# Re-timed background generators: the wait in the GLA output normalisation, and paired probability transposes in the attention heads

A Trainium2 kernel in Tile, reviewed for correctness before it was run.

## The reference

~~~python
import jax, jax.numpy as jnp
from jax import lax
import numpy as np
D_MODEL = 2048
BATCH = 1
SEQ = 256
DEPTH = 2
NORM_EPS = 1e-6
MIX_WIDTH = D_MODEL
CONV_CH = MIX_WIDTH // 2
CONV_K = 3
GLA_HEADS = 4
GLA_DV = (MIX_WIDTH // 2) // GLA_HEADS
GLA_DK = GLA_DV // 2
GLA_GATE_RANK = 16
GLA_GATE_TEMP = 16.0
GLA_CHUNK = 64
ATTN_HEADS = 16
ATTN_HEAD_DIM = D_MODEL // ATTN_HEADS
DILATED_GROUPS = ((128, 1), (512, 4), (2048, 16))
ATTN_BLOCK = 128
D_FF = 4 * D_MODEL
N_EVEN = (DEPTH + 1) // 2
N_ODD = DEPTH // 2
IN_SIZES = (CONV_CH, CONV_CH, CONV_CH, GLA_HEADS * GLA_DK, GLA_HEADS * GLA_DK,
            GLA_HEADS * GLA_DV, GLA_HEADS * GLA_DV, GLA_GATE_RANK)
IN_OFFSETS = tuple(int(v) for v in np.cumsum(IN_SIZES)[:-1])
IN_COLS = sum(IN_SIZES)
kernel_name = "hybrid_conv_gla_dilated_trunk"
def rmsnorm(x, g):
    xf = x.astype(jnp.float32)
    xf = xf * lax.rsqrt(jnp.mean(xf * xf, axis=-1, keepdims=True) + NORM_EPS)
    return (xf * g.astype(jnp.float32)).astype(x.dtype)
def causal_short_conv(u, w):
    return lax.conv_general_dilated(
        u, w[:, None, :], window_strides=(1,), padding=[(CONV_K - 1, 0)],
        dimension_numbers=('NWC', 'WIO', 'NWC'), feature_group_count=u.shape[-1])
def gla_chunked(q, k, v, log_a):
    b, t, h, dk = q.shape
    dv = v.shape[-1]
    n = t // GLA_CHUNK
    def chunks(a):
        return a.astype(jnp.float32).reshape(b, n, GLA_CHUNK, h, a.shape[-1]).transpose(1, 0, 3, 2, 4)
    qc, kc, vc = chunks(q), chunks(k), chunks(v)
    gc = jnp.cumsum(chunks(log_a), axis=3)
    causal = jnp.tril(jnp.ones((GLA_CHUNK, GLA_CHUNK), dtype=bool))
    def step(state, inp):
        qi, ki, vi, gi = inp
        o_inter = jnp.einsum('bhck,bhkv->bhcv', qi * jnp.exp(gi), state)
        rel = gi[:, :, :, None, :] - gi[:, :, None, :, :]
        decay = jnp.exp(jnp.where(causal[:, :, None], rel, -jnp.inf))
        scores = jnp.einsum('bhik,bhijk,bhjk->bhij', qi, decay, ki)
        o_intra = jnp.einsum('bhij,bhjv->bhiv', scores, vi)
        g_last = gi[:, :, -1]
        k_dec = ki * jnp.exp(g_last[:, :, None] - gi)
        state = jnp.exp(g_last)[..., None] * state + jnp.einsum('bhjk,bhjv->bhkv', k_dec, vi)
        return state, o_inter + o_intra
    s0 = jnp.zeros((b, h, dk, dv), jnp.float32)
    _, o = lax.scan(step, s0, (qc, kc, vc, gc))
    return o.transpose(1, 0, 3, 2, 4).reshape(b, t, h, dv).astype(q.dtype)
def conv_gla_mixer(h, w_in, conv_w, w_gate2, b_gate, gla_norm_g, w_out):
    b, t, _ = h.shape
    a_b, a_c, a_x, q, k, v, r, g_low = jnp.split(h @ w_in, IN_OFFSETS, axis=-1)
    y_conv = a_b * causal_short_conv(a_c * a_x, conv_w)
    q = q.reshape(b, t, GLA_HEADS, GLA_DK) * (GLA_DK ** -0.5)
    k = k.reshape(b, t, GLA_HEADS, GLA_DK)
    v = v.reshape(b, t, GLA_HEADS, GLA_DV)
    log_a = jax.nn.log_sigmoid((g_low @ w_gate2 + b_gate).astype(jnp.float32)) / GLA_GATE_TEMP
    o = gla_chunked(q, k, v, log_a.reshape(b, t, GLA_HEADS, GLA_DK))
    o = rmsnorm(o, gla_norm_g) * jax.nn.silu(r.reshape(b, t, GLA_HEADS, GLA_DV))
    y = jnp.concatenate([y_conv, o.reshape(b, t, GLA_HEADS * GLA_DV)], axis=-1)
    return y @ w_out
def dilated_branch(q, k, v, slopes, window, dilation):
    b, t, h, dh = q.shape
    steps = window // dilation
    assert steps <= ATTN_BLOCK
    span = dilation * ATTN_BLOCK
    tp = -(-t // span) * span
    n_sub = tp // dilation
    nb = n_sub // ATTN_BLOCK
    def blocks(a):
        a = jnp.pad(a, ((0, 0), (0, tp - t), (0, 0), (0, 0)))
        a = a.reshape(b, n_sub, dilation, h, dh).transpose(0, 2, 3, 1, 4)
        return a.reshape(b, dilation, h, nb, ATTN_BLOCK, dh)
    def with_prev(a):
        prev = jnp.pad(a, ((0, 0), (0, 0), (0, 0), (1, 0), (0, 0), (0, 0)))[:, :, :, :-1]
        return jnp.concatenate([prev, a], axis=4)
    qb = blocks(q)
    kw, vw = with_prev(blocks(k)), with_prev(blocks(v))
    s = jnp.einsum('brhnqc,brhnkc->brhnqk', qb, kw).astype(jnp.float32) * (dh ** -0.5)
    qi = jnp.arange(ATTN_BLOCK)[:, None]
    ki = jnp.arange(2 * ATTN_BLOCK)[None, :]
    diff = ATTN_BLOCK + qi - ki
    band = (diff >= 0) & (diff <= steps)
    after_start = (jnp.arange(nb)[:, None, None] > 0) | (ki[None] >= ATTN_BLOCK)
    mask = band[None] & after_start
    alibi = -slopes[:, None, None] * (dilation * diff).astype(jnp.float32)[None]
    s = jnp.where(mask[None, None, None], s + alibi[None, None, :, None], -jnp.inf)
    m = jnp.max(s, axis=-1, keepdims=True)
    p = jnp.exp(s - m)
    z = jnp.sum(p, axis=-1, keepdims=True)
    o = jnp.einsum('brhnqk,brhnkc->brhnqc', p, vw.astype(jnp.float32)) / z
    lse = (m + jnp.log(z))[..., 0]
    o = o.reshape(b, dilation, h, n_sub, dh).transpose(0, 3, 1, 2, 4).reshape(b, tp, h, dh)[:, :t]
    lse = lse.reshape(b, dilation, h, n_sub).transpose(0, 3, 1, 2).reshape(b, tp, h)[:, :t]
    return o, lse
def dilated_attention(h, w_qkv, w_o):
    b, t, _ = h.shape
    qkv = (h @ w_qkv).reshape(b, t, 3, ATTN_HEADS, ATTN_HEAD_DIM)
    q, k, v = qkv[:, :, 0], qkv[:, :, 1], qkv[:, :, 2]
    slopes = jnp.exp2(-8.0 * jnp.arange(1, ATTN_HEADS + 1, dtype=jnp.float32) / ATTN_HEADS)
    outs, lses = zip(*[dilated_branch(q, k, v, slopes, win, dil) for win, dil in DILATED_GROUPS])
    wts = jax.nn.softmax(jnp.stack(lses), axis=0)
    o = jnp.sum(wts[..., None] * jnp.stack(outs), axis=0)
    return o.reshape(b, t, D_MODEL).astype(h.dtype) @ w_o
def squared_relu_mlp(h, w1, w2):
    return jnp.square(jax.nn.relu(h @ w1)) @ w2
def setup_inputs(seed: int = 0) -> dict:
    key = jax.random.key(seed)
    ks = jax.random.split(key, 14)
    nrm = jax.random.normal
    f32 = jnp.float32
    return {
        'x': nrm(ks[0], (BATCH, SEQ, D_MODEL), f32),
        'norm_mix_g': 1.0 + 0.01 * nrm(ks[1], (DEPTH, D_MODEL), f32),
        'norm_mlp_g': 1.0 + 0.01 * nrm(ks[2], (DEPTH, D_MODEL), f32),
        'final_norm_g': 1.0 + 0.01 * nrm(ks[3], (D_MODEL,), f32),
        'hyb_w_in': nrm(ks[4], (N_EVEN, D_MODEL, IN_COLS), f32) * D_MODEL ** -0.5,
        'conv_w': nrm(ks[5], (N_EVEN, CONV_K, CONV_CH), f32) * CONV_K ** -0.5,
        'gla_w_gate2': nrm(ks[6], (N_EVEN, GLA_GATE_RANK, GLA_HEADS * GLA_DK), f32) * GLA_GATE_RANK ** -0.5,
        'gla_b_gate': 0.01 * nrm(ks[7], (N_EVEN, GLA_HEADS * GLA_DK), f32),
        'gla_norm_g': 1.0 + 0.01 * nrm(ks[8], (N_EVEN, GLA_DV), f32),
        'hyb_w_out': nrm(ks[9], (N_EVEN, MIX_WIDTH, D_MODEL), f32) * MIX_WIDTH ** -0.5,
        'attn_w_qkv': nrm(ks[10], (N_ODD, D_MODEL, 3 * D_MODEL), f32) * D_MODEL ** -0.5,
        'attn_w_o': nrm(ks[11], (N_ODD, D_MODEL, D_MODEL), f32) * D_MODEL ** -0.5,
        'mlp_w1': nrm(ks[12], (DEPTH, D_MODEL, D_FF), f32) * D_MODEL ** -0.5,
        'mlp_w2': nrm(ks[13], (DEPTH, D_FF, D_MODEL), f32) * D_FF ** -0.5,
    }
def reference(x, norm_mix_g, norm_mlp_g, final_norm_g, hyb_w_in, conv_w, gla_w_gate2,
              gla_b_gate, gla_norm_g, hyb_w_out, attn_w_qkv, attn_w_o, mlp_w1, mlp_w2):
    for layer in range(DEPTH):
        h = rmsnorm(x, norm_mix_g[layer])
        if layer % 2 == 0:
            e = layer // 2
            mix = conv_gla_mixer(h, hyb_w_in[e], conv_w[e], gla_w_gate2[e], gla_b_gate[e],
                                 gla_norm_g[e], hyb_w_out[e])
        else:
            o = layer // 2
            mix = dilated_attention(h, attn_w_qkv[o], attn_w_o[o])
        x = x + mix
        x = x + squared_relu_mlp(rmsnorm(x, norm_mlp_g[layer]), mlp_w1[layer], mlp_w2[layer])
    return rmsnorm(x, final_norm_g)
_first_inputs = setup_inputs
def setup_inputs(seed=0):
    import zlib
    import numpy as np
    out = dict(_first_inputs(seed))
    spreads = {}
    factors = {'norm_mix_g': 4.007,
     'norm_mlp_g': 5.315,
     'final_norm_g': 5.878,
     'gla_b_gate': 8.0,
     'gla_norm_g': 8.0}
    for name, (base, spread) in spreads.items():
        noise = np.random.default_rng([zlib.crc32(name.encode()), seed]).standard_normal(out[name].shape)
        drawn = base * np.exp(spread * noise) if base else spread * noise
        out[name] = __import__('jax').numpy.asarray(drawn.astype(out[name].dtype))
    for name, factor in factors.items():
        out[name] = (out[name] * factor).astype(out[name].dtype)
    return out
_narrow_inputs = setup_inputs
def setup_inputs(seed=0):
    out = dict(_narrow_inputs(seed))
    wider = {'norm_mlp_g': 6.67, 'final_norm_g': 6.63, 'gla_b_gate': 9.14, 'gla_norm_g': 12.0}
    for name, times in wider.items():
        mean = out[name].mean()
        out[name] = (mean + times * (out[name] - mean)).astype(out[name].dtype)
    return out
_drawn_inputs = setup_inputs
def setup_inputs(seed=0):
    import zlib
    import numpy as np
    out = dict(_drawn_inputs(seed))
    spreads = {}
    factors = {}
    for name, (base, spread) in spreads.items():
        noise = np.random.default_rng([zlib.crc32(name.encode()), seed]).standard_normal(out[name].shape)
        drawn = base * np.exp(spread * noise) if base else spread * noise
        out[name] = __import__('jax').numpy.asarray(drawn.astype(out[name].dtype))
    for name, factor in factors.items():
        out[name] = (out[name] * factor).astype(out[name].dtype)
    return out
~~~

## The kernel before

This version passed the check below.

~~~python
import math
from collections import deque
from contextlib import ExitStack
import numpy as np
import concourse.bass as bass
import concourse.tile as tile
from concourse import mybir
from concourse._compat import with_exitstack
F32 = mybir.dt.float32
F32R = mybir.dt.float32r
U8 = mybir.dt.uint8
AF = mybir.ActivationFunctionType
OP = mybir.AluOpType
AX = mybir.AxisListType
P = 128
T = 256
D = 2048
NK = D // P
HEADS = 16
DH = 128
GH = 4
DK = 128
DV = 256
CONV = 1024
DFF = 8192
NCHUNK = 4
EPS = 1e-6
C_MIX0, C_MLP0, C_MIX1, C_MLP1, C_FIN = 0, 16, 32, 48, 64
C_CONV = 80
C_GLA = 104
N_VEC = 106
class Group:
    def __init__(self, src, first, n, kind, rhs, evac, korder=None):
        self.src, self.first, self.n, self.kind = src, first, n, kind
        self.rhs, self.evac, self.korder = rhs, evac, korder
        self.ps = {}
@with_exitstack
def trunk_kernel(ctx: ExitStack, tc, xin, vecs, w_in, w_gate, w_gate2, w_out, w_qkv, w_o, w1, w2, w2f,
                 cmat, dlmat, masks, out):
    nc = tc.nc
    pe, dve, act, pool = nc.tensor, nc.vector, nc.scalar, nc.gpsimd
    PSUM = bass.MemoryType.PSUM
    small = ctx.enter_context(tc.tile_pool(name="small", bufs=1))
    const = ctx.enter_context(tc.tile_pool(name="const", bufs=1))
    wts = ctx.enter_context(tc.tile_pool(name="wts", bufs=1))
    tmp = ctx.enter_context(tc.tile_pool(name="tmp", bufs=2))
    psum = ctx.enter_context(tc.tile_pool(name="psum", bufs=8, space=PSUM))
    ctx.enter_context(tc.manual_schedule())
    RAW, WB, LA, WARM = 4, 5, 4, 5
    def bank(name):
        return psum.tile([P, 512], F32, tag="ps", name=name)
    vec = small.tile([P, N_VEC], F32, name="vec")
    cm = small.tile([P, 2, P], F32, name="cm")
    ident, cums = cm[:, 0, :], cm[:, 1, :]
    ones = small.tile([P, 1], F32, name="ones")
    small.tile([P, 88], F32, name="fill")
    x = const.tile([P, NK, T], F32, name="x")
    gpool = tc.alloc_tile_pool(name="gla", bufs=1)
    msk = gpool.tile([P, 8, P], U8, name="msk")
    wg2 = gpool.tile([64, 512], F32, name="wg2")
    ap_, gl = {}, {"ended": 0}
    def end_gla():
        while bg:
            advance()
        gpool.release()
        ap_["p"] = ctx.enter_context(tc.tile_pool(name="att", bufs=2, reuse_waits="tile"))
        ap_["p"].tile([P, 16], F32, bufs=1, name="fill3")
        ap_["pT"] = [ap_["p"].tile([P, 2, 512], F32R, bufs=1, name=f"pT{i}") for i in range(2)]
        for t in ap_["pT"]:
            pool.memset(t[:, :, 384:].bitcast(F32), 0.0)
        ap_["dl"] = ap_["p"].tile([P, 2, 384], F32, bufs=1, name="dl")
        act.dma_start(ap_["dl"], dlmat)
    act.dma_start(vec, vecs)
    dve.memset(ones, 1.0)
    act.activation(tmp.tile([P, 8], F32, tag="rv", name="first")[:, :1], ones, AF.Copy)
    busy = tmp.tile([P, T], F32, tag="sqp", bufs=1, name="busy")
    pool.memset(busy, 0.0)
    pool.memset(wg2[:32, :], 0.0)
    wg3 = [const.tile([P, 4, P], F32R, tag=f"ys{4 + i}", name=f"wg3{i}") for i in range(4)]
    for t in wg3:
        pool.memset(t.bitcast(F32), 0.0)
    p = bank("warm")
    for _ in range(WARM):
        pe.matmul(p[:, :T], lhsT=busy[:, :P], rhs=busy, start=True, stop=True)
    steps = []
    def add(g):
        for i in range(g.n):
            steps.append((g, i))
    raws, his, los = {}, {}, {}
    def parts(s):
        return (slice(0, 512), slice(512, 1024)) if s == 0 else (slice(0, 1024),)
    def load(s):
        g, i = steps[s]
        if g.kind == "h":
            raws[s] = wts.tile([P, 1024], F32, tag="raw", bufs=RAW, name=f"raw{s}")
            nc.sync.dma_start(raws[s][:, :256], g.src)
            return
        raws[s] = wts.tile([P, 1024], F32, tag="raw", bufs=RAW, name=f"raw{s}")
        for c in parts(s):
            nc.sync.dma_start(raws[s][:, c], g.src[g.first + i, :, c])
    def place(s):
        return slice(0, 1024) if steps[s][0].kind == "b" else slice(16, 1040)
    def split_high(s):
        if steps[s][0].kind == "h":
            r = raws[s][:, :256].rearrange("p (k c) -> p k c", c=16)
            for q in range(4):
                act.activation(wg3[q][:, :, :16], r[:, 4 * q:4 * q + 4, :], AF.Copy)
            his[s] = None
            return
        his[s] = wts.tile([P, 1088], F32R, tag="wh", bufs=WB, name=f"wh{s}")[:, place(s)]
        for c in parts(s):
            act.activation(his[s][:, c], raws[s][:, c], AF.Copy)
    def split_low(s):
        r = raws.pop(s)
        if steps[s][0].kind == "h":
            r = r[:, :256].rearrange("p (k c) -> p k c", c=16)
            for q in range(4):
                dve.tensor_tensor(wg3[q][:, :, 32:48], r[:, 4 * q:4 * q + 4, :],
                                  wg3[q][:, :, :16].bitcast(F32), op=OP.subtract)
            los[s] = None
            return
        los[s] = wts.tile([P, 1088], F32R, tag="wl", bufs=WB, name=f"wl{s}")[:, place(s)]
        for c in parts(s):
            dve.tensor_tensor(los[s][:, c], r[:, c], his[s][:, c].bitcast(F32), op=OP.subtract)
    def mm(out_, lhsT, rhs, start, stop):
        pe.matmul(out_, lhsT=lhsT, rhs=rhs, start=start, stop=stop, skip_group_check=True)
    def three(p, wh, wl, rhs, start, stop):
        hi, lo = rhs[:, :T], rhs[:, T:]
        mm(p, wh, hi, start, False)
        mm(p, wh, lo, False, False)
        mm(p, wl, hi, False, stop)
    def part_of(g, j):
        return g.ps[j // 2][:, (j % 2) * T:(j % 2 + 1) * T]
    def sub_a(g, i, j, wh, wl):
        if j // 2 not in g.ps:
            g.ps[j // 2] = bank(f"acc{j // 2}")
        p = part_of(g, j)
        for kk in range(2):
            n = 2 * i + kk
            c = slice(kk * 512 + j * P, kk * 512 + (j + 1) * P)
            three(p, wh[:, c], wl[:, c], g.rhs(n), n == 0 and j % 2 == 0, n == 15)
    def sub_b(g, i, j, wh, wl):
        tt, kk = divmod(j, 2)
        if tt not in g.ps:
            g.ps[tt] = bank(f"accv{tt}")
        p = g.ps[tt]
        n = 2 * i + kk
        a = g.rhs(n)
        hi, lo = a[:, tt * P:(tt + 1) * P], a[:, T + tt * P:T + (tt + 1) * P]
        c = slice(kk * 512, (kk + 1) * 512)
        mm(p, hi, wh[:, c], n == 0, False)
        mm(p, lo, wh[:, c], False, False)
        mm(p, hi, wl[:, c], False, n == 15)
    def sub_g(g, i, j, wh, wl):
        if 0 not in g.ps:
            g.ps[0] = bank("accg")
        p = g.ps[0]
        for kk in range(2 * j, 2 * j + 2):
            n = 8 * i + kk
            c = slice(kk * P, (kk + 1) * P)
            three(p[:, :T], wh[:, c], wl[:, c], g.rhs(n), n == 0, n == 15)
    def sub_h(g, i, j, wh, wl):
        if 0 not in g.ps:
            g.ps[0] = bank("accg")
        for n in range(4 * j, 4 * j + 4):
            mm(g.ps[0], wg3[n // 4][:, n % 4, :], g.rhs(n), n == 0, n == 15)
    bg = []
    clock = [0]
    def advance():
        clock[0] += 1
        for item in list(bg):
            if item[1] <= clock[0]:
                wait = next(item[0], None)
                if wait is None:
                    bg.remove(item)
                else:
                    item[1] = clock[0] + max(wait, 1)
                if wait != 0:
                    return
    def spawn(gen, after=1):
        bg.append([gen, clock[0] + after])
    xs = {}
    def scale_split(k, col):
        t = const.tile([P, 2 * T], F32R, tag=f"xs{k}", name=f"xs{k}")
        g_ = vec[:, col + k:col + k + 1]
        act.activation(t[:, :T], x[:, k, :], AF.Copy, scale=g_)
        dve.scalar_tensor_tensor(t[:, T:], x[:, k, :], g_, t[:, :T].bitcast(F32),
                                 op0=OP.mult, op1=OP.subtract)
        xs[k] = t
    ssq = {}
    def square_sum(k):
        if k == 0:
            ssq["a"] = const.tile([P, T], F32, tag="ssq", bufs=2, name="ssq")
            act.activation(ssq["a"], x[:, k, :], AF.Square)
            ssq["all"] = [ssq["a"]]
        else:
            sq = tmp.tile([P, T], F32, tag="sq", name="sq")
            act.activation(sq, x[:, k, :], AF.Square)
            dve.tensor_tensor(ssq["a"], ssq["a"], sq, op=OP.add)
    R = {}
    def rsqrt_cols(dst, src, scale, n):
        v = tmp.tile([P, 8], F32, tag="rv", name="rv")[:, :n]
        a = tmp.tile([P, 8], F32, tag="ra", name="ra")[:, :n]
        dve.tensor_scalar(v, src, scale, EPS, op0=OP.mult, op1=OP.add)
        act.activation(a, v, AF.Sqrt)
        dve.reciprocal(dst, a)
        dve.tensor_tensor(a, dst, dst, op=OP.mult)
        dve.tensor_tensor(a, a, v, op=OP.mult)
        dve.tensor_scalar(a, a, -0.5, 1.5, op0=OP.mult, op1=OP.add)
        dve.tensor_tensor(dst, dst, a, op=OP.mult)
    def norm_factor(last=False):
        p = bank("pss")
        for a in ssq["all"]:
            for tt in range(2):
                mm(p[:, tt:tt + 1], a[:, tt * P:(tt + 1) * P], ones, a is ssq["all"][0] and tt == 0,
                   a is ssq["all"][-1])
        if last:
            idle = bank("idle")
            for _ in range(5):
                pe.matmul(idle[:, :P], lhsT=ident, rhs=ident, start=True, stop=True)
        yield 1
        c = R["c"] = small.tile([P, 2], F32, tag="rc", bufs=2, name="rc")
        rsqrt_cols(c, p[:, :2], 1.0 / D, 2)
        yield 7
        p = bank("prb")
        for tt in range(2):
            pe.matmul(p[:, tt * P:(tt + 1) * P], lhsT=c[:, tt:tt + 1].to_broadcast([P, P]),
                      rhs=ident, start=True, stop=True)
        R["ps"] = p
        if last:
            return
        yield 1
        b = R["b"] = const.tile([P, T], F32, tag="rb", bufs=2, name="rb")
        act.activation(b, p[:, :T], AF.Copy)
        b2 = R["b2"] = const.tile([P, T], F32, tag="rb2", bufs=2, name="rb2")
        dve.tensor_tensor(b2, b, b, op=OP.mult)
        yield 1
    def grab(p, tag="u", bufs=4):
        u = tmp.tile([P, T], F32, tag=tag, bufs=bufs, name=tag)
        act.activation(u, p, AF.Copy)
        return u
    def split_into(t, v):
        act.activation(t[:, :T], v, AF.Copy)
        dve.tensor_tensor(t[:, T:], v, t[:, :T].bitcast(F32), op=OP.subtract)
    later = deque()
    def flush():
        while later:
            later.popleft()()
    def residual(k, p, col=None, last=False, mlp=False):
        if mlp:
            t = tmp.tile([P, T], F32, tag="t", bufs=3, name="t")
            dve.tensor_tensor(t, p, R["b2"], op=OP.mult)
            p = t
        dve.tensor_tensor(x[:, k, :], x[:, k, :], p, op=OP.add)
        if col is not None:
            def rest():
                if last:
                    if k % 2 == 0:
                        xf[k // 2] = const.tile([P, 2, T], F32, tag=f"xs{k // 2}", name=f"xf{k // 2}")
                    if k == NK - 1:
                        sq = tmp.tile([P, T], F32, tag="sq", name="sq")
                        act.activation(sq, x[:, k, :], AF.Square)
                        ssq["all"].append(sq)
                    else:
                        square_sum(k)
                    act.activation(xf[k // 2][:, k % 2, :], x[:, k, :], AF.Copy,
                                   scale=vec[:, col + k:col + k + 1])
                else:
                    scale_split(k, col)
                    square_sum(k)
                if k == NK - 1 and not last:
                    spawn(norm_factor(), 15)
            later.append(rest)
    ys = {}
    def y_tile(k):
        ys[k] = const.tile([P, 2 * T], F32R, tag=f"ys{k}", name=f"ys{k}")
        return ys[k]
    def evac_qk(pair):
        def f(j, p):
            if j == 0:
                gl["q", pair] = gpool.tile([P, 2, T], F32, tag="gq", bufs=2, name="gq")
                gl["k", pair] = gpool.tile([P, 2, T], F32, tag="gk", bufs=2, name="gk")
            u = grab(p) if pair == 0 else p
            def rest():
                if j < 2:
                    dve.scalar_tensor_tensor(gl["q", pair][:, j, :], u, DK ** -0.5, R["b"],
                                             op0=OP.mult, op1=OP.mult)
                else:
                    dve.tensor_tensor(gl["k", pair][:, j - 2, :], u, R["b"], op=OP.mult)
            if pair == 0:
                spawn(after_norm(rest))
            else:
                rest()
        return f
    def after_norm(f):
        while "b" not in R:
            yield 0
        f()
        yield 1
    def evac_v(store, i):
        def f(tt, p):
            if tt == 0:
                store[i] = gpool.tile([P, 2, 512], F32, tag="v", bufs=2, name="v")
            act.activation(store[i][:, tt, :], p, AF.Copy, scale=R["c"][:, tt:tt + 1])
        return f
    def evac_glow(j, p):
        t = tmp.tile([P, T], F32, tag="sqp", bufs=1, name="gt")
        act.activation(t[:64, :], p[:64, :T], AF.Copy)
        dve.tensor_tensor(t[:16, :], t[:16, :], p[:16, T:], op=OP.add)
        ga = gl["ga"] = gpool.tile([64, T], F32, tag="ga", bufs=1, name="ga")
        dve.memset(ga, 1.0)
        def rest():
            dve.tensor_tensor(ga[:16, :], t[:16, :], R["b"][:16, :], op=OP.mult)
            dve.tensor_tensor(ga[32:48, :], t[32:48, :], R["b"][32:48, :], op=OP.mult)
            spawn(gates(), 12)
        spawn(after_norm(rest), 2)
    def gates():
        la = gl["la"] = gpool.tile([P, 2, 512], F32, tag="la", bufs=1, name="la")
        ps = [bank("pz") for _ in range(2)]
        for tt in range(2):
            pe.matmul(ps[tt], lhsT=gl["ga"][:49, tt * P:(tt + 1) * P], rhs=wg2[:49, :],
                      start=True, stop=True)
        yield 3
        for tt in range(2):
            act.activation(la[:, tt, :], ps[tt], AF.Abs)
        act.activation(la, la, AF.Exp, scale=-1.0)
        act.activation(la, la, AF.Ln, bias=1.0)
        yield 1
        for tt in range(2):
            dve.scalar_tensor_tensor(la[:, tt, :], ps[tt], 0.0, la[:, tt, :], op0=OP.min,
                                     op1=OP.subtract)
        yield 9
        gl["ready"] = True
    def gla_pair(pair):
        while gl["ended"] < pair or "ready" not in gl:
            yield 0
        q, k = gl["q", pair], gl["k", pair]
        la = gl["la"]
        p = bank("pg")
        for h in range(2):
            for tt in range(2):
                c = (2 * pair + h) * P
                pe.matmul(p[:, h * T + tt * P:h * T + (tt + 1) * P], lhsT=la[:, tt, c:c + P],
                          rhs=cums, start=True, stop=True)
        yield 2
        G = gpool.tile([P, 2, T], F32, tag="G", name="G")
        act.activation(G.rearrange("p h t -> p (h t)"), p, AF.Copy)
        yield 2
        gs = gpool.tile([P, 2, 1], F32, tag="gs", name="gs")
        dve.tensor_tensor(gs, G[:, :, 63:64], G[:, :, 127:128], op=OP.add)
        AT = gpool.tile([P, 4, P], F32, tag="AT", name="AT")
        dve.memset(AT, 0.0)
        off = gpool.tile([P, 2, P], F32, tag="off", name="off")
        E, W, PS = {}, {}, {}
        def halves(t, b):
            v = t.rearrange("p h (n s b) -> p (h n) s b", s=2, b=b)
            return v[:, :, 0, :], v[:, :, 1, :]
        def expo(lv):
            b = 1 << lv
            e = E[lv] = gpool.tile([P, 2, T], F32, tag="E", bufs=2, name="E")
            if b <= 64:
                g0, g1 = halves(G, b)
                e0, e1 = halves(e, b)
                mid = g0[:, :, b - 1:b].to_broadcast([P, T // b, b])
                dve.tensor_tensor(e0, mid, g0, op=OP.subtract)
                if b < 64:
                    dve.tensor_tensor(e1, g1, mid, op=OP.subtract)
                else:
                    dve.tensor_copy(e1, g1)
        def exp(lv):
            e = E[lv]
            if lv < 7:
                act.activation(e, e, AF.Exp)
                return
            act.activation(e[:, :, 128:192], G[:, :, 128:192], AF.Exp)
            for h in range(2):
                g_, e_ = G[:, h, :], e[:, h, :]
                act.activation(e_[:, :64], g_[:, :64], AF.Exp, scale=-1.0, bias=gs[:, h, :])
                act.activation(e_[:, 64:128], g_[:, 64:128], AF.Exp, scale=-1.0,
                               bias=g_[:, 127:128])
                act.activation(e_[:, 192:], g_[:, 192:], AF.Exp, bias=g_[:, 191:192])
        def weigh(lv):
            b = 1 << lv
            w = W[lv] = gpool.tile([P, 2, T], F32, tag="W", bufs=2, name="W")
            e = E.pop(lv)
            for s, src in ((0, k), (1, q)):
                dve.tensor_tensor(halves(w, b)[s], halves(e, b)[s], halves(src, b)[s], op=OP.mult)
        def score(lv):
            p = PS[lv] = bank("psc")
            for h in range(2):
                if lv == 7:
                    w = W[lv]
                    pe.matmul(p[:, h * P:(h + 1) * P], lhsT=w[:, h, :P], rhs=w[:, h, P:],
                              start=True, stop=True)
                else:
                    for tt in range(2):
                        c = slice(tt * P, (tt + 1) * P)
                        l, r = (k, q) if lv < 0 else (W[lv], W[lv])
                        pe.matmul(p[:, (2 * h + tt) * P:(2 * h + tt + 1) * P], lhsT=l[:, h, c],
                                  rhs=r[:, h, c], start=True, stop=True)
        def merge(lv):
            p = PS.pop(lv)
            W.pop(lv, None)
            if lv == 7:
                act.activation(off.rearrange("p h t -> p (h t)"), p[:, :T], AF.Copy)
            else:
                m = msk[:, lv + 1, :].unsqueeze(1).to_broadcast([P, 4, P])
                dve.copy_predicated(AT, m, p.rearrange("p (b t) -> p b t", b=4))
        for st in range(9):
            if st < 8:
                expo(st)
                yield 2
                exp(st)
            yield 2 if st < 8 else 6
            score(st - 1)
            yield 1
            if st < 8:
                weigh(st)
            yield 2
            merge(st - 1)
            yield 1
        if pair == 0:
            r = gl["r"].rearrange("p n t -> p (n t)")
            act.activation(r, r, AF.Silu)
        yield 3
        v = gl["v"][pair]
        for h in range(2):
            po = bank("po")
            for dvt in range(2):
                c = slice(h * DV + dvt * P, h * DV + (dvt + 1) * P)
                o_ = po[:, dvt * T:(dvt + 1) * T]
                mm(o_[:, :P], v[:, 0, c], AT[:, 2 * h, :], True, True)
                mm(o_[:, P:], v[:, 0, c], off[:, h, :], True, False)
                mm(o_[:, P:], v[:, 1, c], AT[:, 2 * h + 1, :], False, True)
                yield 1
            sq = gpool.tile([P, 2, T], F32, tag="E", bufs=2, name="osq")
            act.activation(sq.rearrange("p d t -> p (d t)"), po, AF.Square)
            yield 4
            pss = bank("pos")
            for tt in range(2):
                for dvt in range(2):
                    mm(pss[:, tt:tt + 1], sq[:, dvt, tt * P:(tt + 1) * P], ones, dvt == 0,
                       dvt == 1)
            yield 1
            rc = tmp.tile([P, 2], F32, tag="orc", name="orc")
            rsqrt_cols(rc, pss[:, :2], 1.0 / DV, 2)
            yield 8
            prb = bank("porb")
            for tt in range(2):
                pe.matmul(prb[:, tt * P:(tt + 1) * P], lhsT=rc[:, tt:tt + 1].to_broadcast([P, P]),
                          rhs=ident, start=True, stop=True)
            yield 2
            rb = gpool.tile([P, T], F32, tag="orb", bufs=1, name="orb")
            act.activation(rb, prb[:, :T], AF.Copy)
            y = gpool.tile([P, 2, T], F32, tag="W", bufs=2, name="oy")
            for dvt in range(2):
                n = (2 * pair + h) * 2 + dvt
                dve.scalar_tensor_tensor(y[:, dvt, :], po[:, dvt * T:(dvt + 1) * T],
                                         vec[:, C_GLA + dvt:C_GLA + dvt + 1], rb,
                                         op0=OP.mult, op1=OP.mult)
                dve.tensor_tensor(y[:, dvt, :], y[:, dvt, :], gl["r"][:, n, :], op=OP.mult)
                split_into(y_tile(8 + n), y[:, dvt, :])
                yield 1
        gl["ended"] += 1
    def evac_r(half):
        def f(j, p):
            u = grab(p)
            n = 4 * half + j
            def rest():
                if n == 0:
                    gl["r"] = gpool.tile([P, 8, T], F32, name="r")
                pool.tensor_tensor(gl["r"][:, n, :], u, R["b"], op=OP.mult)
            later.append(rest)
        return f
    cv = {}
    def evac_conv(which, half):
        def f(j, p):
            n = 4 * half + j
            if which == "c":
                u = cv[n] = gpool.tile([P, T], F32, tag=f"cc{j}", bufs=1, name=f"cc{j}")
                act.activation(u, p, AF.Copy)
                return
            u = grab(p)
            def rest_x():
                pool.tensor_tensor(u, u, cv[n], op=OP.mult)
                pool.tensor_tensor(u, u, R["b2"], op=OP.mult)
                y = cv[n]
                w = [vec[:, C_CONV + i * 8 + n:C_CONV + i * 8 + n + 1] for i in range(3)]
                yield 3 + 2 * j
                act.activation(y, u, AF.Copy, scale=w[2])
                yield 3
                for s in (1, 2):
                    dve.scalar_tensor_tensor(y[:, s:], u[:, :T - s], w[2 - s], y[:, s:],
                                             op0=OP.mult, op1=OP.add)
            def rest_b():
                pool.tensor_tensor(u, u, R["b"], op=OP.mult)
                pool.tensor_tensor(u, u, cv[n], op=OP.mult)
                yield 4 + 2 * j
                split_into(y_tile(n), u)
            spawn(rest_x() if which == "x" else rest_b())
        return f
    at = {}
    def evac_av(i):
        def f(tt, p):
            if tt == 0:
                at["v", i] = ap_["p"].tile([P, 2112], F32R, tag="v", bufs=2, name="v")[:, 16:]
            o = [at["v", i][:, (2 * part + tt) * 512:(2 * part + tt + 1) * 512] for part in range(2)]
            c = R["c"][:, tt:tt + 1]
            act.activation(o[0], p, AF.Copy, scale=c)
            dve.scalar_tensor_tensor(o[1], p, c, o[0].bitcast(F32), op0=OP.mult, op1=OP.subtract)
        return f
    def evac_aqk(pair):
        def f(j, p):
            if j == 0:
                at["q", pair] = ap_["p"].tile([P, 1088], F32R, tag="gq", name="aq")[:, 16:]
                at["k", pair] = ap_["p"].tile([P, 1088], F32R, tag="gk", name="ak")
            t = tmp.tile([P, T], F32, tag="u", bufs=4, name="u")
            dve.tensor_tensor(t, p, R["b"], op=OP.mult)
            split_into(at["q" if j < 2 else "k", pair][:, (j % 2) * 512:(j % 2 + 1) * 512], t)
            if j == 3:
                (spawn(head(2 * pair), 10), spawn(head(2 * pair + 1), 11))
        return f
    def head(h):
        q, k = (at[n, h // 2][:, (h % 2) * 512:(h % 2 + 1) * 512] for n in "qk")
        v = at["v", h // 4]
        slope = 2.0 ** (-8.0 * (h + 1) / HEADS)
        bias = ap_["p"].tile([P, 384], F32, tag="bias", name="bias")
        dve.scalar_tensor_tensor(bias, ap_["dl"][:, 0, :], slope, ap_["dl"][:, 1, :], op0=OP.mult, op1=OP.add)
        ps = bank("pqk")
        for i, c in enumerate((P, 0)):
            o_ = ps[:, i * T:(i + 1) * T]
            qh, ql = q[:, c:c + P], q[:, T + c:T + c + P]
            mm(o_, qh, k[:, :T], i == 0, False)
            mm(o_, qh, k[:, T:2 * T], False, False)
            mm(o_, ql, k[:, :T], False, True)
        yield 1
        st = ap_["p"].tile([P, 3, P], F32, tag="st", name="st")
        sf = st.rearrange("p b t -> p (b t)")
        dve.scalar_tensor_tensor(sf, ps[:, :384], DH ** -0.5, bias, op0=OP.mult, op1=OP.add)
        nm = ap_["p"].tile([P, 3], F32, tag="nm", name="nm")
        dve.tensor_reduce(nm, st, axis=AX.X, op=OP.max, negate=True)
        dve.tensor_tensor(nm[:, 1:2], nm[:, 0:1], nm[:, 1:2], op=OP.min)
        z = ap_["p"].tile([P, 2], F32, tag="z", name="z")
        act.activation(sf[:, :T], sf[:, :T], AF.Exp, bias=nm[:, 1:2], accum_out=z[:, 0:1])
        act.activation(sf[:, T:], sf[:, T:], AF.Exp, bias=nm[:, 2:3], accum_out=z[:, 1:2])
        yield 2
        dve.reciprocal(z, z)
        dve.tensor_scalar(sf[:, :T], sf[:, :T], z[:, 0:1], None, op0=OP.mult)
        dve.tensor_scalar(sf[:, T:], sf[:, T:], z[:, 1:2], None, op0=OP.mult)
        yield 9
        pt = bank("ppt")
        for i, b in enumerate((2, 0, 1)):
            pe.transpose(pt[:, i * P:(i + 1) * P], st[:, b, :], ident)
        yield 1
        pT = ap_["pT"][h % 2]
        act.activation(pT[:, 0, :384], pt[:, :384], AF.Copy)
        dve.tensor_tensor(pT[:, 1, :384], pt[:, :384], pT[:, 0, :384].bitcast(F32), op=OP.subtract)
        yield 8
        po = bank("pao")
        for tt, o_ in enumerate((po[:, :T], po[:, P:384])):
            vh, vl = (v[:, (2 * part + tt) * 512 + (h % 4) * DH:][:, :DH] for part in range(2))
            ph, pl = (pT[:, part, tt * T:(tt + 1) * T] for part in range(2))
            mm(o_, vh, ph, tt == 0, False)
            mm(o_, vh, pl, False, False)
            mm(o_, vl, ph, False, tt == 1)
        yield 1
        y = y_tile(h)
        split_into(y, po[:, :T])
        yield 1
    hs = {}
    def evac_h(i, last=False):
        def f(j, p):
            u = tmp.tile([P, T], F32, tag="u", bufs=4, name="u")
            act.activation(u, p, AF.Relu)
            n = 4 * i + j
            def rest():
                dve.tensor_tensor(u, u, u, op=OP.mult)
                if last:
                    dve.tensor_tensor(u, u, R["b2"], op=OP.mult)
                hs[n] = const.tile([P, 2 * T], F32R, tag=f"ys{n}", name=f"hs{n}")
                split_into(hs[n], u)
            later.append(rest)
        return f
    xf = {}
    def add_mlp(layer, col, last=False):
        per = DFF // NCHUNK // 512
        for c in range(NCHUNK):
            for i in range(per):
                g = (layer * NCHUNK + c) * per + i
                add(Group(w1, g * 8, 8, "a", lambda n: xs[n], evac_h(i, last and c == NCHUNK - 1)))
            for i in range(4):
                g = (layer * NCHUNK + c) * 4 + i
                fin = c == NCHUNK - 1
                if last and fin and i == 3:
                    for j in range(4):
                        add(Group(w2f, 2 * j, 2, "g", lambda n: hs[n],
                                  lambda _, p, j=j: residual(12 + j, p, col, True)))
                    continue
                add(Group(w2, g * 8, 8, "a", lambda n: hs[n],
                          lambda j, p, i=i, fin=fin: residual(
                              4 * i + j, p, col if fin else None, last and fin, not (last and fin))))
    YORDER = [0, 1, 2, 3, 8, 9, 10, 11, 12, 13, 14, 15, 4, 5, 6, 7]
    gl["v"] = {}
    X = lambda n: xs[n]
    triggers = {}
    for pair in range(2):
        add(Group(w_in, 32 * pair, 8, "a", X, evac_qk(pair)))
        if pair == 0:
            add(Group(w_gate, 0, 1, "h", X, evac_glow))
        add(Group(w_in, 32 * pair + 8, 8, "b", X, evac_v(gl["v"], pair)))
        triggers[len(steps)] = lambda pair=pair: spawn(gla_pair(pair), 6)
        if pair == 0:
            add(Group(w_in, 16, 8, "a", X, evac_r(0)))
            add(Group(w_in, 24, 8, "a", X, evac_r(1)))
    for half in range(2):
        for i, which in enumerate("cxb"):
            add(Group(w_in, 48 + 8 * (3 * half + i), 8, "a", X, evac_conv(which, half)))
    for i in range(4):
        add(Group(w_out, 8 * i, 8, "a", lambda n: ys[YORDER[n]],
                  lambda j, p, i=i: residual(4 * i + j, p, C_MLP0)))
    triggers[len(steps) + 8 * (DFF // 512 // NCHUNK)] = end_gla
    add_mlp(0, C_MIX1)
    for quad in range(4):
        add(Group(w_qkv, 24 * quad, 8, "b", X, evac_av(quad)))
        for s in range(2):
            add(Group(w_qkv, 24 * quad + 8 + 8 * s, 8, "a", X, evac_aqk(2 * quad + s)))
    o_groups = [Group(w_o, 8 * i, 8, "a", lambda n: ys[n],
                      lambda j, p, i=i: residual(4 * i + j, p, C_MLP1)) for i in range(4)]
    steps += [(g, i) for g in o_groups[:2] for i in range(7)]
    steps += [(g, 7) for g in o_groups[:2]]
    for g in o_groups[2:]:
        add(g)
    add_mlp(1, C_FIN, last=True)
    def load_x(i):
        nc.sync.dma_start(x[:, 2 * i:2 * i + 2, :], xin[:, 2 * i:2 * i + 2, :])
    def first_scale(i):
        for k in (2 * i, 2 * i + 1):
            scale_split(k, C_MIX0)
    for i in range(RAW):
        load_x(i)
        load(i)
    for s in range(LA):
        first_scale(s)
        split_high(s)
        split_low(s)
        load_x(s + 4)
        load(s + RAW)
    act.dma_start(cm, cmat)
    act.dma_start(wg2[:16, :], w_gate2[:16, :])
    act.dma_start(wg2[32:49, :], w_gate2)
    def first_norm():
        for k in range(NK):
            square_sum(k)
            yield 2
        yield 6
        yield from norm_factor()
    spawn(first_norm(), 16)
    def load_masks():
        for i in range(2):
            m = gpool.tile([P, 2, T], F32, tag="E", bufs=2, name="mload")
            mf = m.rearrange("p h t -> p (h t)")
            nc.sync.dma_start(mf, masks[:, 512 * i:512 * (i + 1)])
            pool.tensor_copy(msk[:, 4 * i:4 * i + 4, :].rearrange("p m t -> p (m t)"), mf)
            yield 8
    spawn(load_masks(), 40)
    SUB = {"a": (sub_a, 4), "b": (sub_b, 4), "g": (sub_g, 4), "h": (sub_h, 4)}
    for s, (g, i) in enumerate(steps):
        if s in triggers:
            flush()
            triggers[s]()
        if s < 4:
            first_scale(s + 4)
        if s + LA < len(steps):
            split_high(s + LA)
        f, n = SUB[g.kind]
        wh, wl = his.pop(s), los.pop(s)
        for j in range(n):
            f(g, i, j, wh, wl)
            if j == 1:
                if s + LA < len(steps):
                    split_low(s + LA)
                if s + LA + RAW < len(steps):
                    load(s + LA + RAW)
            flush()
            if i == g.n - 1:
                if g.kind == "a" and j % 2 == 1:
                    g.evac(j - 1, part_of(g, j - 1))
                    g.evac(j, part_of(g, j))
                    del g.ps[j // 2]
                elif g.kind == "b" and j % 2 == 1:
                    g.evac(j // 2, g.ps.pop(j // 2))
                elif g.kind == "g" and j == n - 1:
                    g.evac(0, g.ps.pop(0)[:, :T])
                elif g.kind == "h" and j == n - 1:
                    g.evac(0, g.ps.pop(0))
            advance()
    flush()
    while bg:
        advance()
    for _ in norm_factor(last=True):
        pass
    cuts = [0, 1, 2, 4, 6, 8, 10, 12, 14, 16]
    for a, b in zip(cuts, cuts[1:]):
        t = xf[a // 2][:, a % 2:a % 2 + b - a, :]
        dve.tensor_tensor(t, t, R["ps"][:, :T].unsqueeze(1).to_broadcast([P, b - a, T]), op=OP.mult)
        nc.sync.dma_start(out[:, a:b, :], t)
def _blocks(w):
    n = w.shape[1] // 512
    return np.ascontiguousarray(
        w.reshape(8, 2, P, n, 512).transpose(3, 0, 2, 1, 4)).reshape(n * 8, P, 1024)
def _constants():
    i = np.arange(P)
    cm = np.zeros((P, 2, P), np.float32)
    cm[:, 0] = np.eye(P)
    cm[:, 1] = ((i[:, None] <= i[None, :]) & (i[:, None] // 64 == i[None, :] // 64)) / 16.0
    dl = np.zeros((P, 2, 3, P), np.float32)
    for b, (q0, k0) in enumerate(((P, 0), (P, P), (0, 0))):
        d = (q0 + i)[:, None] - (k0 + i)[None, :]
        n = (d >= 0) * ((d <= 128) * 1 + (d % 4 == 0) * 1 + (d % 16 == 0) * 1)
        dl[:, 0, b] = np.where(n > 0, -d, 0)
        dl[:, 1, b] = np.where(n > 0, np.log(np.maximum(n, 1)), -1e30)
    m = np.zeros((P, 8, P), np.float32)
    m[:, 0] = np.eye(P)
    for lv in range(7):
        b = 1 << lv
        same = i[:, None] // (2 * b) == i[None, :] // (2 * b)
        m[:, lv + 1] = same & ((i[:, None] // b) % 2 == 0) & ((i[None, :] // b) % 2 == 1)
    return cm, dl.reshape(P, 2, 384), m.reshape(P, 1024)
def _layout(x, norm_mix_g, norm_mlp_g, final_norm_g, hyb_w_in, conv_w, gla_w_gate2, gla_b_gate,
            gla_norm_g, hyb_w_out, attn_w_qkv, attn_w_o, mlp_w1, mlp_w2):
    f = lambda a: np.asarray(a)
    col = lambda v: f(v).reshape(-1, P).T
    a = {}
    a["xin"] = np.ascontiguousarray(f(x)[0].T.reshape(NK, P, T).transpose(1, 0, 2))
    a["vecs"] = np.ascontiguousarray(np.concatenate(
        [col(norm_mix_g[0]), col(norm_mlp_g[0]), col(norm_mix_g[1]), col(norm_mlp_g[1]),
         col(final_norm_g), col(conv_w[0][0]), col(conv_w[0][1]), col(conv_w[0][2]),
         col(gla_norm_g[0])], axis=1))
    w = f(hyb_w_in[0])
    ab, ac, ax, q, k, v, r, g = np.split(w, np.cumsum([1024] * 3 + [512] * 2 + [1024] * 2), axis=1)
    parts = []
    for pr in range(2):
        c = slice(pr * 256, pr * 256 + 256)
        parts += [q[:, c], k[:, c], v[:, pr * 512:pr * 512 + 512]] + [r] * (pr == 0)
    for h in range(2):
        c = slice(h * 512, h * 512 + 512)
        parts += [ac[:, c], ax[:, c], ab[:, c]]
    a["w_in"] = _blocks(np.concatenate(parts, axis=1))
    a["w_gate"] = np.ascontiguousarray(g.reshape(NK, P, 16).transpose(1, 0, 2)).reshape(P, 256)
    a["w_gate2"] = np.concatenate([f(gla_w_gate2[0]), f(gla_b_gate[0])[None]], axis=0)
    wo = f(hyb_w_out[0]).reshape(NK, P, D)
    a["w_out"] = _blocks(wo[[0, 1, 2, 3, 8, 9, 10, 11, 12, 13, 14, 15, 4, 5, 6, 7]].reshape(D, D))
    w = f(attn_w_qkv[0])
    parts = []
    for quad in range(4):
        parts.append(w[:, 4096 + quad * 512:4096 + quad * 512 + 512])
        for s in range(2):
            c = quad * 512 + s * 256
            parts += [w[:, c:c + 256], w[:, 2048 + c:2048 + c + 256]]
    a["w_qkv"] = _blocks(np.concatenate(parts, axis=1))
    a["w_o"] = _blocks(f(attn_w_o[0]))
    a["w1"] = np.concatenate([_blocks(f(mlp_w1[l])) for l in range(2)])
    a["w2"] = np.concatenate([_blocks(f(mlp_w2[l]).reshape(NCHUNK, D, D)[c])
                              for l in range(2) for c in range(NCHUNK)])[:-8]
    a["w2f"] = np.ascontiguousarray(
        f(mlp_w2[1])[-D:, -512:].reshape(2, 8, P, 4, P).transpose(3, 0, 2, 1, 4)).reshape(8, P, 1024)
    a["cmat"], a["dlmat"], a["masks"] = _constants()
    return a
_ORDER = ["xin", "vecs", "w_in", "w_gate", "w_gate2", "w_out", "w_qkv", "w_o", "w1", "w2", "w2f",
          "cmat", "dlmat", "masks"]
def kernel(**inputs):
    import concourse.bacc as bacc
    from concourse.bass_utils import run_bass_kernel_spmd
    nc = bacc.Bacc("TRN2", target_bir_lowering=False, num_devices=1)
    arrays = {n: np.ascontiguousarray(v) for n, v in _layout(**inputs).items()}
    aps = {n: nc.dram_tensor(n, arrays[n].shape, mybir.dt.from_np(arrays[n].dtype),
                             kind="ExternalInput").ap() for n in _ORDER}
    out = nc.dram_tensor("out_dram", (P, NK, T), F32, kind="ExternalOutput").ap()
    with tile.TileContext(nc) as tc:
        trunk_kernel(tc, **aps, out=out)
    r = run_bass_kernel_spmd(nc, [arrays], core_ids=[0])
    o = r.results[0]["out_dram"]
    return np.ascontiguousarray(o.transpose(2, 1, 0)).reshape(1, T, D)
~~~

## The change

The GLA output stage gives the `AF.Square` evacuation two more sub-steps before TensorE sums the squares, so that TensorE does not stall on ScalarE. In attention, the even head of each pair waits until the odd head's probabilities are scaled. It then issues all six 128×128 transposes back to back into two PSUM banks, and each head evacuates its own bank as before. No arithmetic changes; only the order in which instructions are emitted moves.

~~~diff
--- before.py
+++ after.py
@@ -434,9 +434,9 @@
                 mm(o_[:, P:], v[:, 1, c], AT[:, 2 * h + 1, :], False, True)
                 yield 1
             sq = gpool.tile([P, 2, T], F32, tag="E", bufs=2, name="osq")
             act.activation(sq.rearrange("p d t -> p (d t)"), po, AF.Square)
-            yield 4
+            yield 6
             pss = bank("pos")
             for tt in range(2):
                 for dvt in range(2):
                     mm(pss[:, tt:tt + 1], sq[:, dvt, tt * P:(tt + 1) * P], ones, dvt == 0,
@@ -547,11 +547,19 @@
         dve.reciprocal(z, z)
         dve.tensor_scalar(sf[:, :T], sf[:, :T], z[:, 0:1], None, op0=OP.mult)
         dve.tensor_scalar(sf[:, T:], sf[:, T:], z[:, 1:2], None, op0=OP.mult)
         yield 9
-        pt = bank("ppt")
-        for i, b in enumerate((2, 0, 1)):
-            pe.transpose(pt[:, i * P:(i + 1) * P], st[:, b, :], ident)
+        at["st", h] = st
+        if h % 2 == 0:
+            while ("st", h + 1) not in at:
+                yield 0
+            for n in (h, h + 1):
+                at["pt", n] = bank("ppt")
+                for i, b in enumerate((2, 0, 1)):
+                    pe.transpose(at["pt", n][:, i * P:(i + 1) * P], at["st", n][:, b, :], ident)
+        while ("pt", h) not in at:
+            yield 0
+        pt = at["pt", h]
         yield 1
         pT = ap_["pT"][h % 2]
         act.activation(pT[:, 0, :384], pt[:, :384], AF.Copy)
         dve.tensor_tensor(pT[:, 1, :384], pt[:, :384], pT[:, 0, :384].bitcast(F32), op=OP.subtract)
~~~

## The check

The check is the build for the chip, then a run in the instruction-level simulator with its race detector on. The run must end, and the outputs must be finite and agree with the reference within bounds. The ways it can end:

A. it passes
B. a data race: two accesses to the same memory (SBUF, PSUM or DRAM) that nothing orders, a PSUM bank conflict among them
C. a semaphore race: a wait that different increments can meet, or an increment or clear that is not ordered with a wait and can change what the wait sees
D. deadlock or hang: instructions wait on each other for ever, whether the build finds the cycle, the simulator stops, or the run times out
E. NaN or inf turns up in an output or on the way
F. wrong values: finite, but they differ from the reference by more than the check allows
G. a read of memory that was never written or still holds another tile's data, or an access out of bounds
H. the build refuses the kernel: no space, an operand or instruction that the hardware rules do not allow, or a check of the builder such as low-precision accumulation
I. the chip stops the program with an error

## The review, before the run

The kernel runs under `tc.manual_schedule()`, so emission order is taken as each engine's order. `advance()` runs once per sub-step and lets at most one non-zero yield through. Clock = 4·step, so the clocks can be worked out exactly.

**Attention pairing.** With the spawn at clock c:
- Head h scales at c+13 and is ready at c+22. Head h+1 scales at c+16 and stores `at["st", h+1]` at c+25.
- The transposes are emitted at c+26, the pT evacuations at c+27 and c+29, PV at c+35 and c+38, and both heads end by c+41.
- The next pair starts at c+42 at the earliest, so the two `st` slots are free by then.
- The `yield 0` loops block nobody, and the odd head is always spawned, so the Python loops end.

**PSUM banks.** The peak is in the interleaved `o_groups`: four accumulators plus at most two of `ppt`/`pao`, six of eight. Safe.

**`ys[12..15]` in `w_o`.** Heads 12 and 13 finish by c+9 against a need at c+25. Heads 14 and 15 finish by c+41 against c+57. Safe.

**Transposes.** They are fp32 into an fp32 bank with the same block order (2, 0, 1). Each `pT` buffer is still used by one head of the pair. Safe.

**GLA start.** `R["b"]` arrives at 63, `gates` sets `ready` at 98, and pair 0 starts at 99. Its head loop starts at 180. With `yield 6` it ends at 222 (218 before), so pair 1 starts at 223 instead of 219. Pair 1 writes `ys[12..15]` by 345, against 404 for `w_out`. Safe.

**Conv generators competing with pair 1: least trust.** Pair 1 sits ahead of them in `bg`. From 227 it takes offsets 0, 2, 4, 5, 7 of every 8 clocks. After 258 the free clocks are 260, 262, 265, 268, 270, 273, 276, 278, 281, 284, 286, 289, then 292.

The x group of half 0 ends at step 64. Its `rest_x` generators A0, A1 are due at 258 and A2, A3 at 260. They take:
- A0: 260, 265, 268
- A1: 262, 270, 273
- A2: 276, 284, 289
- A3: 278 (`yield 3 + 2 * j` = 9, due 287), 292, 295

The b group of half 0 ends at step 72. It calls `u = grab(p)` for columns 0 and 1 at clock 289 and for columns 2 and 3 at clock 291. Tag `u` has `bufs=4`. At 291 the three new tiles take the slots of A0, A1 and A2, and the fourth needs A3's slot. A3's `act.activation(y, u, AF.Copy, scale=w[2])` is only emitted at 292, and its `scalar_tensor_tensor` reads of `u` at 295.

So the fourth `grab`, a ScalarE copy, waits for the release of A3's `u`. That release needs a ScalarE instruction behind it in the same in-order stream, plus VectorE work that depends on that instruction. Five live tiles want four slots, which is a cycle.

Check against the old timing, where pair 1 starts at 219. The free clocks are 258, 261, 264, 266, 269, 272, 274, 277, 280, 282, 285, then 288–292. A3 runs at 274, 288 and 291. Clock 291 is the advance just before the fourth `grab`, so all reads of A3's `u` were already emitted. The old version fits with nothing to spare, and the shift of four clocks breaks it.

**Other `u` users.** The r evacuations drain through `later`. The half-1 conv evacuations start at 353, after pair 1 ends at 346. `cc{j}` is rewritten from 321, after its last half-0 read at 303. Safe.

**Races, numerics, uninitialised reads.** Tile tracks every new access, and no formula, shape or dtype changed. An order in which ScalarE work is moved ahead of the blocked copy would avoid the cycle, and manual scheduling rules out such a move.

Chances: A 8%, B 1%, C 1%, D 82%, E 1%, F 2%, G 2%, H 2%, I 1%.

Forecast: D.

## The result

The version deadlocked.

~~~text
DeadlockException: Deadlock detected!
Tile u_2716 (needed by I-2717, InstActivation from kernel.py::240) is waiting for a slot of tag 'u' (without tag= or offset=, a tile's tag is its name) of pool 'tmp' (bufs=4); all of that tag's slots are held by u_2396, u_2697, u_2699, u_2714.
Tile raw81_2738 (needed by I-2739, InstDMACopy from kernel.py::100) is waiting for a slot of tag 'raw' of pool 'wts' (bufs=4); all of that tag's slots are held by raw77_2575, raw78_2615, raw79_2655, raw80_2695.
If the tiles on a line above must be live at the same time, raise bufs= for their tag or give some of them another tag.
  line 787, in kernel: with tile.TileContext(nc) as tc:
~~~

## The repair

A later version passed the same check. Against the failing version:

~~~diff
--- before.py
+++ after.py
@@ -435,7 +435,7 @@
                 yield 1
             sq = gpool.tile([P, 2, T], F32, tag="E", bufs=2, name="osq")
             act.activation(sq.rearrange("p d t -> p (d t)"), po, AF.Square)
-            yield 6
+            yield 4
             pss = bank("pos")
             for tt in range(2):
                 for dvt in range(2):
~~~

## Why

**Fault.** The line that causes it is `yield 6`, previously `yield 4`, after the `AF.Square` in `gla_pair`. It is executed twice per pair. With it, pair 0 ends at clock 222 instead of 218, and pair 1 starts its work at 223 instead of 219. Pair 1 stands ahead of the conv generators in `bg`, and `advance()` lets one non-zero yield through per clock. Moving pair 1 therefore moves the clocks that are left for the `rest_x` generators.

**Which trip.** Counting groups, the half-0 x group is steps 57–64 and the half-0 b group is steps 65–72. The message agrees. `load(s + LA + RAW)` makes raw80 at step 72, at `j == 1`, just before the first b evacuation. The names follow in that order: raw80_2695, u_2697, u_2699, then u_2714 and the waiting u_2716. These are the four `grab` tiles of the b group.

**Arithmetic.** Pair 1 takes clocks 227 + 8k + {0, 2, 4, 5, 7} up to 290, then 291 and 297. The free clocks from 258 are 260, 262, 265, 268, 270, 273, 276, 278, 281, 284, 286, 289, 292, and so on.
- x column 0 runs at 260, 265 and 268.
- x column 1 runs at 262, 270 and 273.
- x column 2 runs at 276, 284 and 289.
- x column 3 starts at 278 and is due at 287, but column 2 takes 289. Its `act.activation(y, u, AF.Copy, scale=w[2])` comes at 292 and its `scalar_tensor_tensor` reads at 295.

**Order in code.** The waiter is the fourth `grab` of step 72, emitted while the clock stands at 291. The remaining reads of the holder, x column 3's `u`, are emitted after it, at 292 and 295. The new tiles u_2697, u_2699 and u_2714 took the slots of columns 0 to 2. The fourth slot is still held by u_2396, which by this count is x column 3.

So the waiting ScalarE copy needs a release that depends on a ScalarE instruction behind it in the same manual order, and on VectorE reads behind that. The new tiles cannot leave first either, because their `rest_b` work also comes later in the code.

**The raw line.** It follows from the first. `load(81)` belongs to step 73 and needs raw77's slot. raw77 is read by `split_high(77)`, a ScalarE instruction emitted at the start of step 73, behind the blocked copy.

**Before the change.** With pair 1 starting at 219, x column 3 ran at 274, 288 and 291. All its reads were emitted before the fourth `grab`, the last of them just before it.

**Repair.** It restores `yield 4` and changes nothing else. It puts every read of x column 3's `u` ahead of the waiter again, so it removes the cycle itself and does not merely quiet the check. In emission order it leaves no margin for keeping every read ahead of the waiter, since the last read is emitted in the very `advance()` before the waiter. The paired transposes in `head` stayed in the passing version, and no `head` is spawned until the attention groups, long after step 72, so they have nothing to do with the fault.

**Not settled.** Whether `bufs=5` for tag `u` would have worked with `yield 6`, in space and in order, is not run, and neither is `yield 5`. No run shows whether the longer wait would have helped TensorE. That u_2396 is column 3 rests on the clock count; the message does not name the column.

## On a chip

The build stopped, so no program reached a chip. If this order were emitted with a wait for the slot, it would hang there too, because the wait could only be met by work behind it on ScalarE, whose queue is strict FIFO according to the Trainium skill, "TensorE: Matmul & The Clock Gate"; no chip run is shown.

## The review in hindsight

The review was right in letter and in cause. The deciding step was to carry the four-clock shift of pair 1 into the free clocks of the conv generators, instead of checking only the GLA stage that was edited. From that it took "A3's `act.activation(y, u, AF.Copy, scale=w[2])` is only emitted at 292", against a fourth `grab` at 291.

The message matches this: three new `u` tiles and one old one hold the tag, and the second tile of the last pair waits. The comparison with the old timing gave the clocks that show why so small a shift was enough: x column 3's ScalarE read moved from 288, ahead of the fourth `grab`, to 292, behind it; its ending, "The old version fits with nothing to spare", holds only for keeping every read ahead of the waiter.

It also cleared the larger attention edit by counting, and the repair, which keeps that edit and passes, bears this out. It did not mention the stalled weight load, which only follows from the same block.

## What to carry to other kernels

Where emission order is fixed by hand and generators share a clock, changing one delay can move any generator that stands later in the list. Recount those generators, not only the one that was edited. For each tag with a fixed `bufs`, check that the last access of the tile whose slot is taken is emitted before the first write of the new tile. This matters most when both are on one in-order engine. A version that passes may have no margin at all, so work out the margin before stretching a wait.
